# A change to a kernel

A Trainium2 kernel in Tile for eight cores. Each change is traced through the code before it is run; then its result is given, and at the end why.

## The inputs

From the reference program:

~~~python
D_MODEL = 1024
BATCH = 1
SEQ = 1024
DEPTH = 1
HEAD_DIM = 64
D_MIX = D_MODEL
A_GROUPS = 4
A_WIDTH = A_GROUPS * HEAD_DIM
B_HEADS = 12
B_WIDTH = B_HEADS * HEAD_DIM
CHUNK = 128
DILATED_CONFIGS = ((128, 1), (512, 4), (2048, 16))
NUM_BUCKETS = 32
MAX_DISTANCE = 2048
D_FF = 2816
CONV_WIDTH = 3
IN_COLS = 2 * A_WIDTH + 3 * B_WIDTH
NORM_EPS = 1e-6
NEG_INF = -1e30
kernel_name = "hybrid_gmlp_dilated_attn_convffn"
_first_inputs = setup_float32
_narrow_inputs = setup_float32
~~~

The reference program's inputs, by name, type and shape, before any split over the cores:

~~~text
x: bfloat16 [1, 1024, 1024]
norm_mix_pre: bfloat16 [1, 1024]
norm_mix_post: bfloat16 [1, 1024]
norm_ffn_pre: bfloat16 [1, 1024]
norm_ffn_post: bfloat16 [1, 1024]
w_in: bfloat16 [1, 1024, 2816]
ln_v_gain: bfloat16 [1, 4, 64]
ln_v_bias: bfloat16 [1, 4, 64]
spatial_w: bfloat16 [1, 4, 128, 128]
spatial_b: bfloat16 [1, 4, 128]
rel_bias: bfloat16 [32, 12]
w_out: bfloat16 [1, 1024, 1024]
w_gate: bfloat16 [1, 1024, 2816]
w_up: bfloat16 [1, 1024, 2816]
conv_w: bfloat16 [1, 3, 2816]
conv_b: bfloat16 [1, 2816]
w_down: bfloat16 [1, 2816, 1024]
~~~

## The kernel

This version passes the check below.

~~~python
import math
import numpy as np
import ml_dtypes
from concourse import mybir
import concourse.bass as bass
BF = mybir.dt.bfloat16
F32 = mybir.dt.float32
ACT = mybir.ActivationFunctionType
ALU = mybir.AluOpType
AX = mybir.AxisListType
NEG = -1e30
EPS = 1e-6
DILS = (1, 4, 16)
def input_shard_spec():
    return {}
def _bucket(dist):
    d = np.maximum(dist, 1).astype(np.float32)
    large = 16 + (np.log(d / np.float32(16)) / np.float32(math.log(2048 / 16)) * np.float32(16))
    large = np.minimum(large.astype(np.int32), 31)
    return np.where(dist < 16, dist, large)
def _consts():
    bf = ml_dtypes.bfloat16
    eye = np.eye(128, dtype=np.float32)
    flip = eye[::-1].copy()
    perm2 = np.zeros((4, 128, 128), np.float32)
    for r in range(4):
        for i in range(128):
            perm2[r, i, 4 * (i % 32) + r] = 1
    perm3 = np.zeros((8, 128, 128), np.float32)
    for c in range(8):
        for j in range(128):
            perm3[c, j, 8 * (j % 16) + c] = 1
    triu = np.triu(np.ones((128, 128), np.float32))
    mats = np.concatenate([eye, flip, triu] + list(perm2) + list(perm3), axis=1).astype(bf)
    p = np.arange(128)
    mask2 = (p[:, None] // 32 == np.arange(4)[None]).astype(np.float32)
    mask3 = (p[:, None] // 16 == np.arange(8)[None]).astype(np.float32)
    mask3h = ((p[:, None] - 64) // 16 == np.arange(4)[None]).astype(np.float32)
    masks = np.concatenate([mask2, mask3, mask3h], axis=1).astype(bf)
    onehot = np.zeros((33, 3, 384), np.float32)
    j = np.arange(384)
    for c, dil in enumerate(DILS):
        rel = j - 127
        ok = (rel >= 0) & (rel <= 128)
        if c == 2:
            ok = ok & (rel % 2 == 0) & (rel < 128)
            rel = rel // 2
        b = _bucket(np.clip(rel, 0, 128) * dil)
        for jj in range(384):
            if ok[jj]:
                onehot[b[jj], c, jj] = 1
            else:
                onehot[32, c, jj] = NEG
    corev = np.zeros((8, 128, 4), np.float32)
    for r in range(8):
        s = r % 2
        corev[r, :, 0] = NEG * (1 - s)
        corev[r, :, 1] = np.where(p >= 64, NEG * (1 - s), 0.0)
        corev[r, :, 2] = 1.0 if r > 0 else 0.0
    return mats, masks, onehot.reshape(33, 1152).astype(bf), corev
def kernel(tc, ins, outs):
    nc = tc.nc
    mats_np, masks_np, onehot_np, corev_np = _consts()
    mats_d = nc.inline_tensor(mats_np, "c_mats")
    masks_d = nc.inline_tensor(masks_np, "c_masks")
    onehot_d = nc.inline_tensor(onehot_np, "c_onehot")
    corev_d = nc.inline_tensor(corev_np, "c_core")
    bias_d = nc.dram_tensor("bias_scratch", [2, 1152], BF)
    PE = mybir.EngineType.PE
    SP = mybir.EngineType.SP
    E = mybir.EngineType
    x = ins["x"][0]
    w_in = ins["w_in"][0].rearrange("(k p) c -> p k c", p=128)
    RG = [list(range(8))]
    with (
        tc.tile_pool(name="main", bufs=1) as mp,
        tc.tile_pool(name="rot", bufs=3) as rot,
        tc.tile_pool(name="ga", bufs=1) as ga,
        tc.tile_pool(name="psum", bufs=5, space=bass.MemoryType.PSUM) as pp,
        tc.tile_pool(name="psumo", bufs=1, space=bass.MemoryType.PSUM) as po,
        tc.manual_schedule(engines={PE, SP, E.Activation, E.DVE, E.Pool}),
    ):
        def ps(shape, dt=F32, name="ps"):
            return pp.tile(shape, dt, name=name, tag="ps")
        ident = mp.tile([128, 128], BF, name="ident")
        xts = [ga.tile([128, 1024], BF, name=f"xt{i}", offset=i * 2048) for i in range(8)]
        vecs = mp.tile([104, 128], BF, name="vecs")
        nc.sync.dma_start(out=xts[0][:], in_=x[0:128, :])
        nc.scalar.dma_start(out=ident[:], in_=mats_d[:, 0:128])
        nc.sync.dma_start(out=xts[1][:], in_=x[128:256, :])
        nc.scalar.dma_start(out=vecs[0:8, :], in_=ins["norm_mix_pre"][0].rearrange("(k p) -> k p", p=128))
        nc.scalar.preload_act_table(ACT.Gelu_apprx_tanh)
        pid = nc.partition_id()
        half = pid % 2
        pair = pid // 2
        w_up = mp.tile([128, 8, 2816], BF, name="w_up")
        wo = mp.tile([128, 8, 1024], BF, name="wo", tag="wo")
        mats = mp.tile([128, 14, 128], BF, name="mats")
        masks = mp.tile([128, 16], BF, name="masks")
        corev = mp.tile([128, 4], F32, name="corev")
        rb = mp.tile([33, 2], BF, name="rb")
        wsp = mp.tile([128, 128], BF, name="wsp")
        bsb = mp.tile([128, 128], BF, name="bsb")
        lng = mp.tile([128, 2, 64], BF, name="lng")
        gpost = mp.tile([128, 3, 1024], BF, name="gpost")
        xown = mp.tile([128, 1024], BF, name="xown")
        hank = mp.tile([128, 2, 3, 256], BF, name="hank")
        vcol = mp.tile([128, 104], F32, name="vcol")
        mhalf = mp.tile([128, 8], F32, name="mhalf")
        recv2 = mp.tile([128, 8, 128], BF, name="recv2")
        recv1 = mp.tile([128, 4, 128], BF, name="recv1")
        hT = ga.tile([128, 8, 1024], BF, name="hT", offset=16384)
        wi = ga.tile([128, 8, 512], BF, name="wi", offset=32768)
        onehot = ga.tile([33, 1152], BF, name="onehot", offset=40960)
        ep = tc.tile_pool(name="early", bufs=1)
        early = ep.__enter__()
        QT = early.tile([128, 1024], BF, name="QT")
        KT = early.tile([128, 1024], BF, name="KT")
        QTp = early.tile([64, 1536], BF, name="QTp")
        KTp = early.tile([64, 1536], BF, name="KTp")
        VTp = early.tile([128, 1536], BF, name="VTp")
        QTw = early.tile([128, 1024], BF, name="QTw")
        KTw = early.tile([128, 1024], BF, name="KTw")
        VTw = early.tile([128, 1024], BF, name="VTw")
        ssq = early.tile([128, 8], F32, name="ssq")
        rstd = early.tile([128, 8], F32, name="rstd")
        bsv = early.tile([2, 1152], BF, name="bsv")
        Hm = early.tile([128, 2, 128], BF, name="Hm")
        H3m = early.tile([128, 128], BF, name="H3m")
        send2 = early.tile([128, 8, 128], BF, name="send2")
        guv = early.tile([128, 512], BF, name="guv")
        send1 = early.tile([64, 8, 128], BF, name="send1")
        ap_ = tc.tile_pool(name="att", bufs=1)
        att = ap_.__enter__()
        nc.vector.memset(rb[:], 1.0)
        nc.gpsimd.dma_start(out=onehot[:], in_=onehot_d[:, :])
        nc.gpsimd.dma_start(out=rb[0:32, 0:1], in_=ins["rel_bias"][:, bass.ds(pid, 1)])
        nc.gpsimd.dma_start(out=rb[0:32, 1:2], in_=ins["rel_bias"][:, bass.ds(pair + 8, 1)])
        nc.gpsimd.dma_start(out=corev[:], in_=corev_d[bass.ds(pid, 1), :, :].rearrange("a p c -> (a p) c"))
        for i in range(2, 4):
            nc.sync.dma_start(out=xts[i][:], in_=x[i * 128:(i + 1) * 128, :])
        cols = [512 + pid * 64, 512 + 512 + pair * 64,
                1280 + pid * 64, 1280 + 512 + pair * 64,
                2048 + pid * 64, 2048 + 512 + pair * 64,
                256 + pair * 64, pair * 64]
        for ci in range(0, 4):
            nc.sync.dma_start(out=wi[:, :, ci * 64:(ci + 1) * 64], in_=w_in[:, :, bass.ds(cols[ci], 64)])
        for i in range(4, 8):
            nc.sync.dma_start(out=xts[i][:], in_=x[i * 128:(i + 1) * 128, :])
        for ci in range(4, 8):
            nc.sync.dma_start(out=wi[:, :, ci * 64:(ci + 1) * 64], in_=w_in[:, :, bass.ds(cols[ci], 64)])
        paced = []
        def load(out, in_):
            d = nc.sync.dma_start(out=out, in_=in_)
            if len(paced) >= 2:
                tc.add_manual_dep(d.ins, paced[-2].ins.name,
                                  mybir.DependencyInfo(mybir.DependencyClass.Sync, mybir.DependencyReason.DATA),
                                  reason="pace")
            paced.append(d)
        flip = mats[:, 0, :]
        triu = mats[:, 1, :]
        perm2 = [mats[:, 2 + r, :] for r in range(4)]
        perm3 = [mats[:, 6 + c, :] for c in range(8)]
        mask2 = masks[:, 0:4]
        mask3 = masks[:, 4:12]
        mask3h = masks[:, 12:16]
        kneg = corev[:, 0:1]
        kneg3 = corev[:, 1:2]
        nc.vector.memset(mhalf[:], -0.5)
        V = {}
        for cfg in ("1", "2", "3"):
            V[cfg] = att.tile([128, 8, 2, 128], BF, name=f"V{cfg}")
        z = {}
        for nm, nq in (("h", 4), ("f", 8)):
            z[nm] = att.tile([128, nq, 65], BF, name=f"z{nm}")
        vn = att.tile([128, 4, 128], BF, name="vn")
        wz = mp.tile([128, 256], BF, name="wz")
        nc.vector.memset(wz[:], 0.0)
        for t in (QTp, KTp):
            nc.vector.memset(t[:, 0:512], 0.0)
        nc.vector.memset(VTp[64:128, 0:512], 0.0)
        for t in (QT, QTw):
            nc.vector.memset(t[64:65, :], 0.0)
        def warm(n):
            p = ps([128, 512], F32, "warm")
            for _ in range(n):
                nc.tensor.matmul(p[:, 0:256], wz[:, 0:128], wz[:], start=True, stop=True, skip_group_check=True)
        warm(18)
        def rstd_of(out, src, n, scale):
            nc.vector.tensor_scalar(out, src, scale, EPS, op0=ALU.mult, op1=ALU.add)
            nc.gpsimd.tensor_tensor(out, out, mhalf[:, 0:n], op=ALU.pow)
        hs_ = {}
        def sq_stage(i):
            sq = rot.tile([128, 1024], BF, name="sq", tag="sq", bufs=2)
            nc.scalar.activation(sq[:], xts[i][:], ACT.Square, scale=1.0 / 32, accum_out=ssq[:, i:i + 1])
            rstd_of(rstd[:, i:i + 1], ssq[:, i:i + 1], 1, 1.0)
        def h_stage(i):
            h = rot.tile([128, 1024], BF, name="h", tag="h", bufs=3)
            nc.vector.tensor_scalar(h[:], xts[i][:], rstd[:, i:i + 1], None, op0=ALU.mult)
            hs_[i] = h
        def t_stage(i, act=False):
            pt = ps([128, 8, 128], BF, "pt")
            for k in range(8):
                nc.tensor.transpose(pt[:, k, :], hs_[i][:, k * 128:(k + 1) * 128], ident[:])
            dst = hT[:, :, i * 128:(i + 1) * 128]
            if act:
                nc.scalar.copy(out=dst, in_=pt[:])
            else:
                nc.vector.tensor_copy(out=dst, in_=pt[:])
        def inproj(th, g):
            p = ps([128, 512])
            for k in range(8):
                nc.tensor.matmul(p[:], wi[:, k, g * 128:(g + 1) * 128], hT[:, k, th * 512:(th + 1) * 512], start=k == 0, stop=k == 7)
            return p
        def evac(th, g, p):
            sl = slice(th * 512, (th + 1) * 512)
            slp = slice(512 + th * 512, 1024 + th * 512)
            if g == 0:
                nc.scalar.mul(QT[0:64, sl], p[0:64, :], 0.125)
                nc.vector.tensor_scalar(QTp[:, slp], p[64:128, :], 0.125, None, op0=ALU.mult)
            elif g == 1:
                nc.scalar.copy(out=KT[0:64, sl], in_=p[0:64, :])
                nc.vector.tensor_copy(out=KTp[:, slp], in_=p[64:128, :])
            else:
                nc.scalar.copy(out=VTw[0:64, sl], in_=p[0:64, :])
                nc.vector.tensor_copy(out=VTp[64:128, slp], in_=p[64:128, :])
        def fold(c0, c1):
            for k in range(8):
                nc.vector.tensor_scalar(wi[:, k, c0:c1], wi[:, k, c0:c1], vcol[:, k:k + 1], None, op0=ALU.mult)
        def bias_vectors():
            for c in range(3):
                pb = ps([2, 384], F32, f"pb{c}")
                nc.tensor.matmul(pb[:], rb[:], onehot[:, c * 384:(c + 1) * 384], start=True, stop=True)
                nc.scalar.copy(out=bsv[:, c * 384:(c + 1) * 384], in_=pb[:])
        for i in range(6):
            if i < 4:
                sq_stage(i)
            if 1 <= i <= 4:
                h_stage(i - 1)
            if i >= 2:
                t_stage(i - 2)
            if i == 3:
                bias_vectors()
        pv = ps([128, 8], BF, "pv")
        nc.tensor.transpose(pv[0:128, 0:8], vecs[0:8, :], ident[0:8, 0:8])
        nc.vector.tensor_copy(out=vcol[:, 0:8], in_=pv[:, 0:8])
        fold(0, 256)
        nc.sync.dma_start(out=bias_d[:, :], in_=bsv[:])
        nc.sync.dma_start(out=mats[:], in_=mats_d[:, 128:1920].rearrange("p (a b) -> p a b", b=128))
        nc.sync.dma_start(out=masks[:], in_=masks_d[:, :])
        for h in range(2):
            nc.sync.dma_start(out=hank[:, h, :, :], in_=bass.AP(bias_d, h * 1152, [[1, 128], [384, 3], [1, 256]]))
        nc.sync.dma_start(out=vecs[8:16, :], in_=ins["norm_ffn_pre"][0].rearrange("(k p) -> k p", p=128))
        nc.sync.dma_start(out=vecs[16:38, :], in_=ins["conv_b"][0].rearrange("(k p) -> k p", p=128))
        nc.sync.dma_start(out=vecs[38:104, :], in_=ins["conv_w"][0].rearrange("t (k p) -> (t k) p", p=128))
        nc.sync.dma_start(out=wsp[:], in_=ins["spatial_w"][0][bass.ds(pair, 1), :, :].rearrange("a t s -> (a t) s"))
        nc.sync.dma_start(out=bsb[64:128, :], in_=ins["spatial_b"][0][bass.ds(pair, 1), :].to_broadcast([64, 128]))
        nc.sync.dma_start(out=lng[:, 0, :], in_=ins["ln_v_gain"][0][bass.ds(pair, 1), :].to_broadcast([128, 64]))
        nc.sync.dma_start(out=lng[:, 1, :], in_=ins["ln_v_bias"][0][bass.ds(pair, 1), :].to_broadcast([128, 64]))
        p00 = inproj(0, 0)
        sq_stage(4)
        sq_stage(5)
        h_stage(4)
        p01 = inproj(0, 1)
        sq_stage(6)
        h_stage(5)
        t_stage(4)
        evac(0, 0, p00)
        sq_stage(7)
        h_stage(6)
        t_stage(5)
        evac(0, 1, p01)
        h_stage(7)
        t_stage(6)
        t_stage(7, True)
        for t in (KT, KTw):
            nc.gpsimd.memset(t[64:65, :], 1.0)
        for nm in z:
            nc.gpsimd.memset(z[nm][:], 0.0)
        nc.gpsimd.memset(send2[:], 0.0)
        nc.gpsimd.memset(vn[:, :, 0:64], 0.0)
        for cfg in V:
            nc.gpsimd.memset(V[cfg][:, :, :, 64:128], 1.0)
        p10 = inproj(1, 0)
        p11 = inproj(1, 1)
        evac(1, 0, p10)
        evac(1, 1, p11)
        nc.vector.tensor_copy(out=QTw[0:64, :], in_=QTp[:, bass.ds(half * 512, 1024)])
        nc.vector.tensor_copy(out=KTw[0:64, :], in_=KTp[:, bass.ds(half * 512, 1024)])
        H3 = [hank[:, h, 2, 0:128] for h in range(2)]
        for c in range(2):
            nc.vector.tensor_scalar(Hm[:, c, :], hank[:, 1, c, 128:256], kneg, None, op0=ALU.add)
        nc.vector.tensor_scalar(H3m[:], H3[1], kneg3, None, op0=ALU.add)
        def b4(t):
            return t.rearrange("p (a r) -> p r a", r=4)
        def b8(t):
            return t.rearrange("p (j c) -> p c j", c=8)
        K = 65
        sgc = dict(skip_group_check=True)
        def sbank(dst, tiles, width):
            p = ps([128, len(tiles), width], F32, "s")
            for j, (q, k, bias) in enumerate(tiles):
                nc.tensor.matmul(p[:, j, :], q, k, start=True, stop=False, **sgc)
                for c0, H in bias:
                    nc.tensor.matmul(p[:, j, c0:c0 + 128], H, flip, start=False, stop=False, **sgc)
            nc.vector.tensor_reduce(dst, p[:], axis=AX.X, op=ALU.max)
        m1, m2, m3 = {}, {}, {}
        for nm, nq in (("h", 4), ("f", 8)):
            m1[nm] = att.tile([128, nq], F32, name=f"m1{nm}")
            m2[nm] = att.tile([128, nq], BF, name=f"m2{nm}")
            m3[nm] = att.tile([128, 8], BF, name=f"m3{nm}")
        def max_spread(nm, nq, mask3x):
            nn = nq // 4
            R2 = att.tile([128, 4, nn, 4], BF, name=f"R2{nm}")
            R3 = att.tile([128, 8, nq], BF, name=f"R3{nm}")
            nc.vector.tensor_tensor(
                R2[:], m2[nm][:].rearrange("p (n r) -> p r n", r=4).unsqueeze(3).to_broadcast([128, 4, nn, 4]),
                mask2.unsqueeze(1).unsqueeze(1).to_broadcast([128, 4, nn, 4]), op=ALU.mult)
            nc.vector.tensor_tensor(
                R3[:], m3[nm][:].unsqueeze(2).to_broadcast([128, 8, nq]),
                mask3x.unsqueeze(1).to_broadcast([128, 8, nq]), op=ALU.mult)
            return R2, R3
        def max_perm(nm, nq, R2, R3):
            pm = ps([128, 2, nq], F32, "pm")
            for r in range(4):
                nc.tensor.matmul(pm[:, 0, :], perm2[r], R2[:, r].rearrange("p n j -> p (n j)"), start=r == 0, stop=r == 3, **sgc)
            for c in range(8):
                nc.tensor.matmul(pm[:, 1, :], perm3[c], R3[:, c], start=c == 0, stop=c == 7, **sgc)
            mm = att.tile([128, nq], F32, name=f"mm{nm}")
            nc.vector.tensor_tensor(mm[:], m1[nm][:], pm[:, 0, :], op=ALU.max)
            nc.vector.tensor_tensor(mm[:], mm[:], pm[:, 1, :], op=ALU.max)
            nc.vector.tensor_scalar(z[nm][:, :, 64:65], mm[:].unsqueeze(2), -1.0, None, op0=ALU.mult)
        def max_rows(nm, nq, q_dst):
            for hf in range(nq // 4):
                pr = ps([65, 512], F32, "pr")
                for n in range(4):
                    nc.tensor.matmul(pr[:, n * 128:(n + 1) * 128], z[nm][:, hf * 4 + n, :], ident[:], start=True, stop=True, **sgc)
                if hf == 0:
                    nc.scalar.copy(out=q_dst[64:65, hf * 512:(hf + 1) * 512], in_=pr[64:65, :])
                else:
                    nc.vector.tensor_copy(out=q_dst[64:65, hf * 512:(hf + 1) * 512], in_=pr[64:65, :])
        def kq_group(items):
            p = ps([128, 512], F32, "st")
            off = 0
            offs = []
            for (k, q, H, n, _) in items:
                nc.tensor.matmul(p[:, off:off + n], k, q, start=True, stop=False, **sgc)
                nc.tensor.matmul(p[:, off:off + n], flip, H, start=False, stop=True, **sgc)
                offs.append(off)
                off += n
            P = rot.tile([128, 512], BF, name="P", tag="P", bufs=4)
            nc.scalar.activation(P[:, 0:off], p[:, 0:off], ACT.Exp)
            return (P, offs, items)
        def pv_group(P, offs, items, started):
            for o0, (_, _, _, n, (Vt, outl)) in zip(offs, items):
                for (bank, out, cols) in outl:
                    rhs = cols(P[:, o0:o0 + n])
                    nc.tensor.matmul(out, Vt, rhs, start=bank not in started, stop=False, **sgc)
                    started.add(bank)
        Hf1, Hf2 = hank[:, 0, 0, :], hank[:, 0, 1, :]
        Hh1, Hh2 = hank[:, 1, 0, :], hank[:, 1, 1, :]
        q4, k4 = b4(QT[:]), b4(KT[:])
        q16, k16 = b8(QT[:]), b8(KT[:])
        qw4, kw4 = b4(QTw[:]), b4(KTw[:])
        qw16, kw16 = b8(QTw[:]), b8(KTw[:])
        def f1(n):
            q = QT[0:K, n * 128:(n + 1) * 128]
            if n == 0:
                return (q, KT[0:K, 0:128], [(0, Hf1[:, 0:128])])
            return (q, KT[0:K, (n - 1) * 128:(n + 1) * 128], [(0, Hf1[:, 128:256]), (128, Hf1[:, 0:128])])
        def f2(n, r):
            q = q4[0:K, r, n * 128:(n + 1) * 128]
            if n == 0:
                return (q, k4[0:K, r, 0:128], [(0, Hf2[:, 0:128])])
            return (q, k4[0:K, r, :], [(0, Hf2[:, 128:256]), (128, Hf2[:, 0:128])])
        def f3(c):
            return (q16[0:K, c], k16[0:K, c], [(0, H3[0])])
        def h1(n):
            return (QTw[0:K, 512 + n * 128:640 + n * 128], KTw[0:K, 384 + n * 128:640 + n * 128],
                    [(0, Hm[:, 0, :] if n == 0 else Hh1[:, 128:256]), (128, Hh1[:, 0:128])])
        def h2(r):
            return (qw4[0:K, r, 128:256], kw4[0:K, r, :], [(0, Hm[:, 1, :]), (128, Hh2[:, 0:128])])
        def h3(c):
            return (qw16[0:K, c], kw16[0:K, c], [(0, H3m[:])])
        same = lambda a: a
        Oh = po.tile([128, 512], F32, name="Oh")
        Of = [po.tile([128, 512], F32, name=f"Of{b}") for b in range(2)]
        Vf = lambda cfg, b: V[cfg][:, b, 0, :]
        Vh = lambda cfg, b: V[cfg][:, b, 1, :]
        itH = []
        Oh4 = Oh[:].rearrange("p (a r) -> p r a", r=4)
        Oh16 = Oh[:].rearrange("p (j c) -> p c j", c=8)
        for b in range(3, 8):
            kk = KTw[0:K, b * 128:(b + 1) * 128]
            if b == 3:
                itH.append((kk, QTw[0:K, 512:640], Hm[:, 0, :], 128, (Vh("1", b), [(0, Oh[:, 0:128], same)])))
            else:
                n = min(256, 1024 - b * 128)
                itH.append((kk, QTw[0:K, b * 128:b * 128 + n], Hh1[:, 0:n], n,
                            (Vh("1", b), [(0, Oh[:, (b - 4) * 128:(b - 4) * 128 + n], same)])))
        for r in range(4):
            for b in range(2):
                itH.append((kw4[0:K, r, b * 128:(b + 1) * 128], qw4[0:K, r, 128:256],
                            Hm[:, 1, :] if b == 0 else Hh2[:, 0:128], 128,
                            (Vh("2", b * 4 + r), [(0, Oh4[:, r, :], same)])))
        for c in range(8):
            itH.append((kw16[0:K, c], qw16[0:K, c, 64:128], H3m[:, 64:128], 64,
                        (Vh("3", c), [(0, Oh16[:, c], same)])))
        itF = []
        Of4 = [o[:].rearrange("p (a r) -> p r a", r=4) for o in Of]
        Of16 = [o[:].rearrange("p (j c) -> p c j", c=8) for o in Of]
        for c in range(8):
            itF.append((k16[0:K, c], q16[0:K, c], H3[0], 128,
                        (Vf("3", c), [(0, Of16[0][:, c], lambda a: a[:, 0:64]),
                                      (1, Of16[1][:, c], lambda a: a[:, 64:128])])))
        for r in range(4):
            itF.append((k4[0:K, r, 0:128], q4[0:K, r, :], Hf2[:, 0:256], 256,
                        (Vf("2", r), [(0, Of4[0][:, r, :], lambda a: a[:, 0:128]), (1, Of4[1][:, r, :], lambda a: a[:, 128:256])])))
            itF.append((k4[0:K, r, 128:256], q4[0:K, r, 128:256], Hf2[:, 0:128], 128,
                        (Vf("2", 4 + r), [(1, Of4[1][:, r, :], same)])))
        for b in range(8):
            n = min(256, 1024 - b * 128)
            kk = KT[0:K, b * 128:(b + 1) * 128]
            if b == 3:
                outl = [(0, Of[0][:, 384:512], lambda a: a[:, 0:128]), (1, Of[1][:, 0:128], lambda a: a[:, 128:256])]
            else:
                outl = [(b // 4, Of[b // 4][:, (b % 4) * 128:(b % 4) * 128 + n], same)]
            itF.append((kk, QT[0:K, b * 128:b * 128 + n], Hf1[:, 0:n], n, (Vf("1", b), outl)))
        def groups(items):
            out, cur, w = [], [], 0
            for it in items:
                if w + it[3] > 512:
                    out.append(cur)
                    cur, w = [], 0
                cur.append(it)
                w += it[3]
            out.append(cur)
            return out
        def exp_phase(items, fill={}):
            started = set()
            fl = []
            gs = groups(items)
            for i, g in enumerate(gs):
                fl.append(kq_group(g))
                if i in fill:
                    fill[i]()
                if i >= 2:
                    pv_group(*fl[i - 2], started)
            for j in range(max(0, len(gs) - 2), len(gs)):
                pv_group(*fl[j], started)
        def normalize(dst, O):
            rd = att.tile([64, 512], F32, name="rd", tag="rd", bufs=2)
            nc.scalar.activation(rd[:], O[64:128, :], ACT.Ln)
            nc.scalar.activation(rd[:], rd[:], ACT.Exp, scale=-1.0)
            nc.vector.tensor_tensor(dst, O[0:64, :].rearrange("p (c t) -> p c t", c=4),
                                    rd[:].rearrange("p (c t) -> p c t", c=4), op=ALU.mult)
        sbank(m1["f"][:, 0:1], [f1(0)], 128)
        sbank(m1["f"][:, 1:3], [f1(1), f1(2)], 256)
        fold(256, 512)
        for n in (0, 2):
            sbank(m1["h"][:, n:n + 2], [h1(n), h1(n + 1)], 256)
        for r in (0, 2):
            sbank(m2["h"][:, r:r + 2], [h2(r), h2(r + 1)], 256)
        puv = ps([128, 512], F32, "puv")
        for k in range(8):
            nc.tensor.matmul(puv[:], wi[:, k, 384:512], hT[:, k, bass.ds(half * 512, 512)], start=k == 0, stop=k == 7)
        nc.scalar.activation(guv[:], puv[:], ACT.Gelu_apprx_tanh)
        nc.scalar.preload_act_table_set("natural_log_exp_and_others")
        for c in (0, 4):
            sbank(m3["h"][:, c:c + 4], [h3(c + i) for i in range(4)], 128)
        Rh = max_spread("h", 4, mask3h)
        for th in range(2):
            evac(th, 2, inproj(th, 2))
        nc.vector.tensor_copy(out=VTw[64:128, :], in_=VTp[64:128, bass.ds(half * 512, 1024)])
        max_perm("h", 4, *Rh)
        w_gate = [ga.tile([128, 2816], BF, name=f"w_gate{k}", offset=k * 5632) for k in range(8)]
        load(wo[:, 0:4, :], ins["w_out"][0][256:768, :].rearrange("(p f) d -> p f d", f=4))
        load(wo[0:64, 4:8, :], ins["w_out"][0][768:1024, :].rearrange("(j c) d -> c j d", c=64))
        load(wo[64:128, 4:8, :], ins["w_out"][0][0:256, :].rearrange("(j c) d -> c j d", c=64))
        uv_ = ins["w_up"][0].rearrange("(k p) f -> p k f", p=128)
        gv_ = ins["w_gate"][0].rearrange("(k p) f -> p k f", p=128)
        for k in range(4):
            load(w_up[:, k, :], uv_[:, k, :])
        load(gpost[:, 0, :], ins["norm_mix_post"][0:1, :].to_broadcast([128, 1024]))
        load(gpost[:, 2, :], ins["norm_ffn_pre"][0:1, :].to_broadcast([128, 1024]))
        load(gpost[:, 1, :], ins["norm_ffn_post"][0:1, :].to_broadcast([128, 1024]))
        load(xown[:], x[bass.ds(pid * 128, 128), :])
        for k in range(4, 8):
            load(w_up[:, k, :], uv_[:, k, :])
        for k in range(8):
            load(w_gate[k][:], gv_[:, k, :])
        sbank(m1["f"][:, 3:5], [f1(3), f1(4)], 256)
        sbank(m1["f"][:, 5:7], [f1(5), f1(6)], 256)
        max_rows("h", 4, QTw[:, 512:1024])
        sbank(m1["f"][:, 7:8], [f1(7)], 256)
        sbank(m2["f"][:, 0:4], [f2(0, r) for r in range(4)], 128)
        for r in (0, 2):
            sbank(m2["f"][:, 4 + r:6 + r], [f2(1, r), f2(1, r + 1)], 256)
        for c in (0, 4):
            sbank(m3["f"][:, c:c + 4], [f3(c + i) for i in range(4)], 128)
        Rf = max_spread("f", 8, mask3)
        VTv = VTw[:]
        for cfg, blocks in (("1", lambda b: VTv[:, b * 128:(b + 1) * 128]),
                            ("2", lambda b: b4(VTv)[:, b % 4, (b // 4) * 128:(b // 4) * 128 + 128]),
                            ("3", lambda b: b8(VTv)[:, b, :])):
            pt = ps([128, 8, 128], BF, "vt")
            for b in range(8):
                nc.tensor.transpose(pt[:, b, :], blocks(b), ident[:])
            eng = nc.scalar.copy if cfg != "2" else nc.vector.tensor_copy
            eng(out=V[cfg][:, :, :, 0:64], in_=pt[:].rearrange("p b (h d) -> p b h d", h=2))
        pvt = ps([128, 4, 128], BF, "pvt")
        for c in range(4):
            nc.tensor.transpose(pvt[:, c, :], guv[:, c * 128:(c + 1) * 128], ident[:])
        wT = att.tile([128, 128], BF, name="wT")
        pwt = ps([128, 128], BF, "pwt")
        nc.tensor.transpose(pwt[:], wsp[:], ident[:])
        pv2 = ps([128, 104], BF, "pv2")
        nc.tensor.transpose(pv2[0:128, 0:104], vecs[:, :], ident[0:104, 0:104])
        def gmlp_norm():
            nc.vector.tensor_tensor(wT[:], pwt[:], triu, op=ALU.mult)
            nc.vector.tensor_copy(out=vcol[:, 8:104], in_=pv2[:, 8:104])
            bst = att.tile([128, 4, 6], F32, name="bst")
            mv = att.tile([128, 4, 2], F32, name="mv")
            vr = att.tile([128, 4], F32, name="vr")
            for c in range(4):
                nc.vector.bn_stats(bst[:, c, :], pvt[:, c, 0:64])
                nc.vector.bn_aggr(mv[:, c, :], bst[:, c, :])
            rstd_of(vr[:], mv[:, :, 1], 4, 1.0)
            vh = att.tile([128, 4, 64], F32, name="vh")
            for c in range(4):
                nc.vector.tensor_scalar(vh[:, c, :], pvt[:, c, 0:64], mv[:, c, 0:1], vr[:, c:c + 1], op0=ALU.subtract, op1=ALU.mult)
            nc.gpsimd.tensor_tensor(vh[:], vh[:], lng[:, 0:1, :].to_broadcast([128, 4, 64]), op=ALU.mult)
            nc.gpsimd.tensor_tensor(vn[:, :, 64:128], vh[:], lng[:, 1:2, :].to_broadcast([128, 4, 64]), op=ALU.add)
        exp_phase(itH, {0: lambda: max_perm("f", 8, *Rf), 2: lambda: max_rows("f", 8, QT)})
        gmlp_norm()
        normalize(send2[0:64, bass.ds(half * 4, 4), :], Oh)
        def gmlp_mix():
            pz = ps([128, 4, 128], F32, "pz")
            for c in range(4):
                nc.tensor.matmul(pz[:, c, :], vn[:, c, :], wT[:], start=True, stop=True, **sgc)
            zt = att.tile([128, 4, 128], F32, name="zt")
            nc.vector.tensor_tensor(zt[64:128], pz[64:128], bsb[64:128, :].unsqueeze(1).to_broadcast([64, 4, 128]), op=ALU.add)
            nc.vector.tensor_tensor(send2[64:128, bass.ds(half * 4, 4), :], zt[64:128],
                                    guv[64:128, :].rearrange("p (c t) -> p c t", c=4), op=ALU.mult)
        exp_phase(itF, {3: gmlp_mix})
        with tc.collective(replica_groups=RG, shared_outs=[recv2[:]], sems=1) as cc:
            inc = cc.remote_dma_broadcast_einops(recv2[:], send2[:], remote_sem=cc.sems[0], rearrange="R p S t -> S p R t")
            cc.wait_inc(cc.sems[0], inc, acquire=[recv2[:]])
        for b in range(2):
            normalize(send1[:, b * 4:(b + 1) * 4, :], Of[b])
        with tc.collective(replica_groups=RG, shared_outs=[recv1[:]], sems=1) as cc:
            inc = cc.remote_dma_broadcast_einops(recv1[:], send1[:], remote_sem=cc.sems[0],
                                                 rearrange="R (p f) S t -> S (R p) f t", sizes={"f": 4})
            cc.wait_inc(cc.sems[0], inc, acquire=[recv1[:]])
        ap_.__exit__(None, None, None)
        ep.__exit__(None, None, None)
        lp = tc.tile_pool(name="late", bufs=1, reuse_waits="tile")
        late = lp.__enter__()
        w_down = []
        dv = ins["w_down"][0].rearrange("(f p) d -> p f d", p=128)
        for f0 in range(0, 22, 3):
            f1_ = min(22, f0 + 3)
            wt = late.tile([128, f1_ - f0, 1024], BF, name=f"w_down{f0}")
            load(wt[:], dv[:, f0:f1_, :])
            w_down += [wt[:, j, :] for j in range(f1_ - f0)]
        warm(12)
        xs = rot.tile([128, 4, 128], BF, name="xs", tag="P", bufs=4)
        r2v = recv2[:].rearrange("p (j a) t -> p j a t", a=2)
        nc.vector.tensor_tensor(xs[:], r2v[:, :, 0, :], r2v[:, :, 1, :], op=ALU.add)
        py = [ps([128, 512], F32, f"py{n}") for n in range(2)]
        for n in range(2):
            for j in range(4):
                nc.tensor.matmul(py[n][:], xs[:, j, :], wo[:, 4 + j, n * 512:(n + 1) * 512], start=j == 0, stop=False)
        warm(14)
        for n in range(2):
            for f in range(4):
                nc.tensor.matmul(py[n][:], recv1[:, f, :], wo[:, f, n * 512:(n + 1) * 512], start=False, stop=f == 3)
        def rstd_act(nm, parts):
            b0 = late.tile([128, 2], F32, name=f"b0{nm}")
            nc.vector.tensor_scalar(b0[:, 0:1], parts[:, 0:1], EPS, None, op0=ALU.add)
            nc.scalar.activation(b0[:, 1:2], parts[:, 1:2], ACT.Ln, bias=b0[:, 0:1])
            nc.scalar.activation(b0[:, 1:2], b0[:, 1:2], ACT.Exp, scale=-0.5)
            return b0[:, 1:2]
        def norm_add(nm, pyy, gi, res, out, emit=None):
            s2 = late.tile([128, 2], F32, name=f"s2{nm}")
            ts = []
            for n in range(2):
                sl = slice(n * 512, (n + 1) * 512)
                sq = rot.tile([128, 512], BF, name="sq2", tag="sq2", bufs=2)
                nc.scalar.activation(sq[:], pyy[n][:], ACT.Square, scale=1.0 / 32, accum_out=s2[:, n:n + 1])
                t = rot.tile([128, 512], F32, name="nrm", tag="h", bufs=3)
                nc.vector.tensor_tensor(t[:], pyy[n][:], gpost[:, gi, sl], op=ALU.mult)
                ts.append(t)
            r = rstd_act(nm, s2)
            for n in range(2):
                sl = slice(n * 512, (n + 1) * 512)
                nc.vector.scalar_tensor_tensor(out[:, sl], ts[n][:], r, res[:, sl], op0=ALU.mult, op1=ALU.add)
        x1 = late.tile([128, 1024], F32, name="x1")
        norm_add("a", py, 0, xown, x1)
        s3 = late.tile([128, 2], F32, name="s3")
        xg = rot.tile([128, 1024], BF, name="xg", tag="sq", bufs=2)
        for n in range(2):
            sl = slice(n * 512, (n + 1) * 512)
            sq = rot.tile([128, 512], BF, name="sq3", tag="sq2", bufs=2)
            nc.scalar.activation(sq[:], x1[:, sl], ACT.Square, scale=1.0 / 32, accum_out=s3[:, n:n + 1])
        for n in range(2):
            sl = slice(n * 512, (n + 1) * 512)
            nc.vector.tensor_tensor(xg[:, sl], x1[:, sl], gpost[:, 2, sl], op=ALU.mult)
        s4 = rstd_act("c", s3)
        nc.scalar.preload_act_table(ACT.Gelu_apprx_tanh)
        dg = late.tile([128, 128], BF, name="dg")
        nc.vector.tensor_scalar(dg[:], ident[:], s4, None, op0=ALU.mult)
        warm(30)
        h2T = late.tile([128, 8, 130], BF, name="h2T")
        for n in range(2):
            pt2 = ps([128, 4, 128], F32, "pt2")
            for k in range(4):
                nc.tensor.matmul(pt2[:, k, :], xg[:, (n * 4 + k) * 128:(n * 4 + k + 1) * 128], dg[:], start=True, stop=True, **sgc)
            eng = nc.vector.tensor_copy if n == 0 else nc.scalar.copy
            eng(out=h2T[:, n * 4:n * 4 + 4, 2:130], in_=pt2[:])
        hs = late.tile([128, 8, 2], BF, name="hs")
        nc.vector.tensor_copy(out=hs[:], in_=h2T[:, :, 128:130])
        hr = late.tile([128, 8, 16], BF, name="hr")
        with tc.collective(replica_groups=RG, shared_outs=[hr[:]], sems=1) as cc:
            inc = cc.remote_dma_broadcast_einops(hr[:], hs[:].rearrange("p k t -> p (k t)"), remote_sem=cc.sems[0], repeat="R p f -> S p R f")
            cc.wait_inc(cc.sems[0], inc, acquire=[hr[:]])
        nc.vector.tensor_scalar(h2T[:, :, 0:2], hr[:, bass.ds((pid + 7) % 8, 1), :].rearrange("p a (k t) -> p (a k) t", t=2),
                                corev[:, 2:3], None, op0=ALU.mult)
        gg = late.tile([128, 22, 128], BF, name="gg")
        gu = late.tile([128, 22, 128], BF, name="gu")
        def up_mm(f0, f1x):
            p = ps([128, 4, 128], F32, "up")
            for f in range(f0, f1x):
                for k in range(8):
                    nc.tensor.matmul(p[:, f - f0, :], w_up[:, k, f * 128:(f + 1) * 128], h2T[:, k, 2:130],
                                     start=k == 0, stop=k == 7, **sgc)
            return p
        def gate(f0, f1x, ub):
            n = f1x - f0
            p = ps([128, 3, 130], F32, "gate")
            for f in range(f0, f1x):
                for k in range(8):
                    nc.tensor.matmul(p[:, f - f0, :], w_gate[k][:, f * 128:(f + 1) * 128], h2T[:, k, :],
                                     start=k == 0, stop=k == 7, **sgc)
            a = rot.tile([128, 3, 128], F32, name="ca", tag="ca", bufs=3)
            for f in range(f0, f1x):
                j = f - f0
                cw = [vcol[:, 38 + t * 22 + f:39 + t * 22 + f] for t in range(3)]
                nc.scalar.activation(a[:, j, :], p[:, j, 2:130], ACT.Identity, bias=vcol[:, 16 + f:17 + f], scale=cw[2])
                nc.vector.scalar_tensor_tensor(a[:, j, :], p[:, j, 1:129], cw[1], a[:, j, :], op0=ALU.mult, op1=ALU.add)
                nc.vector.scalar_tensor_tensor(a[:, j, :], p[:, j, 0:128], cw[0], a[:, j, :], op0=ALU.mult, op1=ALU.add)
            return f0, f1x, a
        def gelu(f0, f1x, a):
            nc.scalar.activation(gg[:, f0:f1x, :], a[:, 0:f1x - f0, :], ACT.Gelu_apprx_tanh)
        ub = gu
        for f0 in (0, 4):
            p = up_mm(f0, f0 + 4)
            nc.scalar.copy(out=ub[:, f0:f0 + 4, :], in_=p[:])
        pend = None
        for f0 in range(0, 22, 3):
            nxt = gate(f0, min(22, f0 + 3), ub)
            if pend is not None:
                gelu(*pend)
            if f0 in (6, 9):
                j = 0 if f0 == 6 else 4
                nc.vector.tensor_tensor(gu[:, j:j + 4, :], gg[:, j:j + 4, :], ub[:, j:j + 4, :], op=ALU.mult)
            pend = nxt
        gelu(*pend)
        nc.scalar.preload_act_table_set("natural_log_exp_and_others")
        for f0 in range(8, 22, 4):
            f1x = min(22, f0 + 4)
            p = up_mm(f0, f1x)
            nc.vector.tensor_tensor(gu[:, f0:f1x, :], p[:, 0:f1x - f0, :], gg[:, f0:f1x, :], op=ALU.mult)
        pd = [ps([128, 512], F32, f"pd{n}") for n in range(2)]
        for n in range(2):
            for f in range(22):
                nc.tensor.matmul(pd[n][:], gu[:, f, :], w_down[f][:, n * 512:(n + 1) * 512], start=f == 0, stop=f == 21, **sgc)
        ob = rot.tile([128, 1024], BF, name="ob", tag="sq", bufs=2)
        norm_add("b", pd, 1, x1, ob)
        gath = mp.tile([128, 8, 1024], BF, name="gath", tag="wo")
        with tc.collective(replica_groups=RG, shared_outs=[gath[:]], sems=1) as cc:
            inc = cc.remote_dma_broadcast_einops(gath[:], ob[:], remote_sem=cc.sems[0], repeat="R p f -> S p R f")
            cc.wait_inc(cc.sems[0], inc, acquire=[gath[:]])
        nc.sync.dma_start(out=outs[0][0].rearrange("(r p) d -> p r d", p=128), in_=gath[:])
        lp.__exit__(None, None, None)
~~~

## The check

Each version is built for the chip and then run in the instruction-level simulator with its race detector on. The run must end, and the outputs must be finite and agree with the reference within bounds. A version can fail by a data race, a semaphore race, a deadlock, NaN or inf, wrong values, a read of memory that it has not written, or a refusal by the build. The simulator fills memory that was never written with NaN and refuses most reads of bytes that still belong to an earlier tile. Tile gives a tile its slot at its first write; tiles of one tag take their slots in the order in which the code first writes them, while other ready work may be reordered; a deadlock over slots is found when the kernel is built.

## Change 1, to the kernel above

~~~diff
--- before.py
+++ after.py
@@ -3,6 +3,7 @@
 import ml_dtypes
 from concourse import mybir
 import concourse.bass as bass
+from concourse.libnrt import PhysicalAddress, get_dma_mask_from_physical, logical_to_physical_core_id
 BF = mybir.dt.bfloat16
 F32 = mybir.dt.float32
 ACT = mybir.ActivationFunctionType
@@ -647,8 +648,11 @@
                 j = f - f0
                 cw = [vcol[:, 38 + t * 22 + f:39 + t * 22 + f] for t in range(3)]
                 nc.scalar.activation(a[:, j, :], p[:, j, 2:130], ACT.Identity, bias=vcol[:, 16 + f:17 + f], scale=cw[2])
-                nc.vector.scalar_tensor_tensor(a[:, j, :], p[:, j, 1:129], cw[1], a[:, j, :], op0=ALU.mult, op1=ALU.add)
-                nc.vector.scalar_tensor_tensor(a[:, j, :], p[:, j, 0:128], cw[0], a[:, j, :], op0=ALU.mult, op1=ALU.add)
+            for t in (1, 0):
+                for f in range(f0, f1x):
+                    j = f - f0
+                    nc.vector.scalar_tensor_tensor(a[:, j, :], p[:, j, t:t + 128], vcol[:, 38 + t * 22 + f:39 + t * 22 + f], a[:, j, :],
+                                                   op0=ALU.mult, op1=ALU.add)
             return f0, f1x, a
         def gelu(f0, f1x, a):
             nc.scalar.activation(gg[:, f0:f1x, :], a[:, 0:f1x - f0, :], ACT.Gelu_apprx_tanh)
@@ -656,21 +660,33 @@
         for f0 in (0, 4):
             p = up_mm(f0, f0 + 4)
             nc.scalar.copy(out=ub[:, f0:f0 + 4, :], in_=p[:])
-        pend = None
-        for f0 in range(0, 22, 3):
-            nxt = gate(f0, min(22, f0 + 3), ub)
-            if pend is not None:
-                gelu(*pend)
-            if f0 in (6, 9):
-                j = 0 if f0 == 6 else 4
-                nc.vector.tensor_tensor(gu[:, j:j + 4, :], gg[:, j:j + 4, :], ub[:, j:j + 4, :], op=ALU.mult)
-            pend = nxt
-        gelu(*pend)
-        nc.scalar.preload_act_table_set("natural_log_exp_and_others")
-        for f0 in range(8, 22, 4):
-            f1x = min(22, f0 + 4)
+        pend = []
+        def G(i):
+            pend.append(gate(i * 3, min(22, i * 3 + 3), ub))
+            if len(pend) == 2:
+                gelu(*pend.pop(0))
+        def U(i):
+            f0, f1x = i * 4, min(22, i * 4 + 4)
             p = up_mm(f0, f1x)
             nc.vector.tensor_tensor(gu[:, f0:f1x, :], p[:, 0:f1x - f0, :], gg[:, f0:f1x, :], op=ALU.mult)
+        def early_u(f0):
+            nc.vector.tensor_tensor(gu[:, f0:f0 + 4, :], gg[:, f0:f0 + 4, :], ub[:, f0:f0 + 4, :], op=ALU.mult)
+        G(0)
+        G(1)
+        G(2)
+        early_u(0)
+        G(3)
+        early_u(4)
+        G(4)
+        U(2)
+        G(5)
+        G(6)
+        U(3)
+        G(7)
+        gelu(*pend.pop(0))
+        nc.scalar.preload_act_table_set("natural_log_exp_and_others")
+        U(4)
+        U(5)
         pd = [ps([128, 512], F32, f"pd{n}") for n in range(2)]
         for n in range(2):
             for f in range(22):
@@ -678,8 +694,21 @@
         ob = rot.tile([128, 1024], BF, name="ob", tag="sq", bufs=2)
         norm_add("b", pd, 1, x1, ob)
         gath = mp.tile([128, 8, 1024], BF, name="gath", tag="wo")
-        with tc.collective(replica_groups=RG, shared_outs=[gath[:]], sems=1) as cc:
-            inc = cc.remote_dma_broadcast_einops(gath[:], ob[:], remote_sem=cc.sems[0], repeat="R p f -> S p R f")
-            cc.wait_inc(cc.sems[0], inc, acquire=[gath[:]])
-        nc.sync.dma_start(out=outs[0][0].rearrange("(r p) d -> p r d", p=128), in_=gath[:])
+        with tc.collective(replica_groups=RG, shared_outs=[gath[:]], sems=2) as cc:
+            for arm in tc.SwitchCoreId([E.Pool], n=256):
+                rank = arm.logical % 8
+                phys = [logical_to_physical_core_id((arm.logical - rank + r) % 128, arm.node_id_4, trn_type="TRN2") for r in range(8)]
+                masks_ = [get_dma_mask_from_physical(pr, phys[0]) for pr in phys]
+                pa = PhysicalAddress.from_phys(phys[0], node_id=arm.node_id_4)
+                for n in range(2):
+                    sl = slice(n * 512, (n + 1) * 512)
+                    cc.remote_dma(gath[:, rank, sl], ob[:, sl], remote_sem=cc.sems[n], pid=pa.pnc, routing_id=pa.rid,
+                                  dma_engine_mask=masks_[rank])
+                if rank == 0:
+                    for n in range(2):
+                        cc.wait_inc(cc.sems[n], sum(bin(m).count("1") for m in masks_),
+                                    acquire=[gath[:, :, n * 512:(n + 1) * 512]])
+        for n in range(2):
+            sl = slice(n * 512, (n + 1) * 512)
+            nc.sync.dma_start(out=outs[0][0].rearrange("(r p) d -> p r d", p=128)[:, :, sl], in_=gath[:, :, sl])
         lp.__exit__(None, None, None)
~~~

### Trace

1. The diff, hunk by hunk.
   - Import: adds `PhysicalAddress`, `get_dma_mask_from_physical`, `logical_to_physical_core_id`.
   - `gate`: the two `scalar_tensor_tensor` lines move into a `t in (1, 0)` loop after the activations. It touches PSUM tag "ps", tag "ca" and `vcol`.
   - FFN order: `pend` becomes a list, and `G`, `U`, `early_u` interleave gate and up groups. It touches `gg`, `gu`, `ub` and tag "ps".
   - Final collective: `sems=2`, a `SwitchCoreId` on Pool with 256 arms, `cc.remote_dma` of two 512-column halves into `gath[:, rank, sl]`, and a wait only where `rank == 0`.
   - Output: two DMAs of `[128, 8, 512]` read from `gath`, where there was one.

2. Gate taps. Does the new loop pick the same slices? For t=1 it reads `p[:, j, 1:129]` with `vcol[:, 60 + f]`. The old `cw[1]` is `38 + 22 + f`, the same. For t=0 it reads `p[:, j, 0:128]` with `vcol[:, 38 + f]`, also the same. Each `a[:, j, :]` still takes the Identity write, then tap 1, then tap 0. The last group, i=7, has f0=21 and f1x=22, so only j=0 is touched, and `gelu` reads `a[:, 0:1, :]`. Operands are one PSUM tensor, one SBUF tensor and a `[128,1]` fp32 scalar, so there is a single PSUM tensor input. The Trainium skill's page "PSUM — Partial Sum Buffer" allows VectorE one such input. The arithmetic is unchanged.

3. Does each product read `gg` only after its gelu?
   - G(0): pend has one entry. G(1): gelu of 0..2. G(2): gelu of 3..5. `early_u(0)` reads 0..3, which are written.
   - G(3): gelu of 6..8. `early_u(4)` reads 4..7, which are written.
   - G(4): gelu of 9..11. U(2) covers f=8..11, which are written.
   - G(5), G(6): gelu of 12..14 and 15..17. U(3) reads 12..15, which are written.
   - G(7): gelu of 18..20. The trailing `gelu(*pend.pop(0))` writes 21. U(4) reads 16..19 and U(5) reads 20..21.
   `gu` gets 0..3 and 4..7 from `early_u`, then 8..21 from U, all 22 columns before `pd`. `ub` holds 0..7 from the unchanged loop.

4. Can the interleaving run out of slots? Tag "ca" has 3 buffers and at most two live entries sit in `pend`: G(3) writes the slot of G(0), whose gelu was issued in G(1). Tag "ps" has 5 buffers. Each gate PSUM tile is consumed by its own Identity and tap lines, and each up tile of `U` by its own product. PE reaches U(2)'s matmuls after G(4)'s; the DVE product of U(2) waits for the gelu of 9..11, whose inputs are the taps of G(3), earlier on DVE. ACT runs Identity of G(4), then that gelu. No later instruction is needed by an earlier one. The gelu table is switched away only after the last gelu, so ACT's functions keep their set.

5. The last collective, arm by arm. `phys[r]` comes from `arm.logical - rank + r`; `phys[0]` is the group's rank 0. `pa` is built from `phys[0]` alone. For logical 0, rank is 0 and the destination is core 0 itself. For logical 3, rank is 3 and `gath[:, 3, sl]` goes to core 0. For logical 7, `gath[:, 7, sl]` goes to core 0. All eight writes therefore land on core 0, in disjoint blocks 0..7, each split into two column halves. The removed `remote_dma_broadcast_einops` with `repeat="R p f -> S p R f"` filled `gath` on every core; the new lines fill it on one.

6. Are core 0's waits right? Half n raises `cc.sems[n]`, and the wait is for the summed popcounts of eight masks, one term per sender. Sender r uses `masks_[r]`, computed from `phys[r]` to `phys[0]`, and core 0's list has the same entries. With one increment per engine in the mask the sum is met exactly, and each half has its own semaphore, so one half's completions cannot stand in for the other's. The Trainium skill's DMA page says only the full count means that all data landed; this wait asks for the full sum. How `remote_dma` counts increments per engine is not printed, so the equality rests on that call.

7. May core 0's `gath` bytes be overwritten too early? `gath` has tag "wo" in a pool with `bufs=1`, the slot of `wo`, last read by the `py` matmuls. `shared_outs=[gath[:]]` is kept, so the collective still carries the receiver's readiness; its lines are not printed. `ob` columns come from `norm_add`, written in both halves before the sends.

8. What do cores 1..7 read at the end? The lines `for n in range(2)` with `nc.sync.dma_start(..., in_=gath[:, :, sl])` stand outside the `SwitchCoreId`, so every core issues them. On core 3, which lines wrote its own `gath`? `cc.remote_dma` on core 3 writes core 0's memory; no sender's `pid` is core 3; no memset touches `gath`. The wait with `acquire` sits under `if rank == 0`, so core 3 has none. Could its bytes be written under another name? The slot held `wo`, loaded by `load(wo[...])`, bf16 `[128, 8, 1024]`, the same 16 KiB per partition. So 128 × 8 × 1024 elements on core 3 are either the earlier tile's weights or, if the slot change clears them, never written. The check refuses both readings. No line closes this for seven of eight cores.

9. Could only core 0's output matter? The reads on cores 1..7 execute in any case, and a refused read stops the run before outputs are compared. Whether the output comparison takes one core or all is not printed. If those reads were tolerated, a comparison over all cores would see projection weights where the output belongs.

10. Weighing. The gate rewrite and the G/U order hold by count. The count on `cc.sems` is consistent as far as printed. The read of `gath` on cores 1..7 is met on every schedule, ahead of any value comparison. The forecast is a refused read of bytes that `gath` never received on those cores; the main doubt is whether the simulator applies the refusal to a tile that the collective names as a shared output.

Verdict before the run: it reads memory that it has not written, or goes out of bounds (chance of passing: 37 in 100).

### Result

The version read memory that it had not written, or went out of bounds.

~~~text
concourse.bass_interp.WorkerFailure: Worker process crashed during simulation: 2 (exit code 1), 7 (exit code 1)
Worker 2 raised RuntimeError: Attempt to read data for sbuf tensor gath_1677 (id: 161) accessed memory that's potentially conflicting with
- wo_134 (line 98, id: 17)
(The other workers' errors are in this exception's `raised`, and on stderr.)
~~~

## Trying a fix

Step 8 found this: on worker 2, `gath_1677` (id 161) is read over bytes still held by `wo_134` (line 98, id 17). Worker 7 crashed too; its error is cut. Every core writes `outs`, so each needs all eight blocks, and the repair delivers both halves everywhere.

~~~diff
--- before.py
+++ after.py
@@ -696,17 +696,8 @@
         gath = mp.tile([128, 8, 1024], BF, name="gath", tag="wo")
         with tc.collective(replica_groups=RG, shared_outs=[gath[:]], sems=2) as cc:
-            for arm in tc.SwitchCoreId([E.Pool], n=256):
-                rank = arm.logical % 8
-                phys = [logical_to_physical_core_id((arm.logical - rank + r) % 128, arm.node_id_4, trn_type="TRN2") for r in range(8)]
-                masks_ = [get_dma_mask_from_physical(pr, phys[0]) for pr in phys]
-                pa = PhysicalAddress.from_phys(phys[0], node_id=arm.node_id_4)
-                for n in range(2):
-                    sl = slice(n * 512, (n + 1) * 512)
-                    cc.remote_dma(gath[:, rank, sl], ob[:, sl], remote_sem=cc.sems[n], pid=pa.pnc, routing_id=pa.rid,
-                                  dma_engine_mask=masks_[rank])
-                if rank == 0:
-                    for n in range(2):
-                        cc.wait_inc(cc.sems[n], sum(bin(m).count("1") for m in masks_),
-                                    acquire=[gath[:, :, n * 512:(n + 1) * 512]])
+            for n in range(2):
+                sl = slice(n * 512, (n + 1) * 512)
+                inc = cc.remote_dma_broadcast_einops(gath[:, :, sl], ob[:, sl], remote_sem=cc.sems[n], repeat="R p f -> S p R f")
+                cc.wait_inc(cc.sems[n], inc, acquire=[gath[:, :, sl]])
         for n in range(2):
             sl = slice(n * 512, (n + 1) * 512)
~~~

Each core now receives eight blocks in each column half, and each output DMA waits for its half's own semaphore, 16 increments from eight senders. The gate order, the two sends and the two output DMAs stay. New risks are the strided destination `gath[:, :, sl]` in the broadcast and two broadcasts in one collective; a fault in the reordered feed-forward part could also have been hidden. Both risks look small beside a pattern that already works for the whole tile. Chance of passing: 82 in 100.

The patched version passed the check.

The pass confirms that `gath`, filled on every core, can be read; the patch cures the fault for the check (not run on a chip). "each needs all eight blocks" is not shown: the message asks only for bytes that `gath` owns. "the two sends" do not stay: two broadcasts replace the one-core `cc.remote_dma` calls, giving up the gather to core 0. Keeping it, with the output DMAs on rank 0 alone, was not run.

## Why change 1 failed

Most reads are accepted only where their bytes have been written and no longer belong to an earlier tile; the rule comes from the check's own text. Before the change, `remote_dma_broadcast_einops` with `repeat="R p f -> S p R f"` wrote all of `gath` on every core. After it, every `cc.remote_dma` writes core 0's `gath` alone, while the output DMAs outside the switch still read `gath` on all eight cores. The refusal is the simulator's: on a chip, by the code, the slot on cores 1 to 7 would still hold the weights of `wo`, while rank 0 is unaffected as far as printed.

On a chip. Only the checker objects to this; by the code and the pages no harm to the result on a chip follows (not run).

The trace in hindsight. Step 8 decided it. The result settles the doubt in step 10: the refusal does apply to a tile listed in `shared_outs`. Step 9's question, which cores' outputs are compared, is not answered by the patched version, since it gives every core the full result. Step 6's mask sum is not tested either: the failing version stopped at the read, and the patched version takes its counts from the broadcasts. Step 7 rests on unprinted readiness lines; the pass agrees with it for the broadcasts. Step 8's remark that core 3 has no wait is true of its arm only: `cc.wait_inc` merely declares a count, and a read after the join waits for the largest count over the arms, to which the join pads the arms that announced less. That padded count brings no data to core 3, so the step's finding stands. The gate rewrite and the G/U order of steps 2 to 4 ran unchanged in the patched version and passed with it.

To carry over. When an all-to-all push becomes a gather to one core, check whether the reads after the switch still run on every core, and which line writes that buffer on the cores that no longer receive.
